# A change to a kernel

A Trainium2 kernel in raw Bass. Each change is traced through the code before it is run; then its result is given, and at the end why.

## The inputs

From the reference program:

~~~python
D_MODEL = 1024
BATCH = 1
SEQ = 512
DEPTH = 2
CHUNK = 64
N_MIXERS = 4
Q_BLOCK = 128
EPS = 1e-6
NEG_INF = -1e30
CONV_WIDTH = 3
MLA_HEADS = 16
MLA_Q_LORA = 256
MLA_KV_LORA = 256
MLA_NOPE = 64
MLA_ROPE = 32
MLA_V = 64
ROPE_THETA = 10000.0
GMLP_BLOCK = 128
GMLP_HALF = 2 * D_MODEL
GMLP_GROUPS = 8
GMLP_GC = GMLP_HALF // GMLP_GROUPS
SWA_WINDOW = 128
WIN_CHUNKS = SWA_WINDOW // CHUNK
WIN_KEYS = WIN_CHUNKS * CHUNK
SWA_Q_HEADS = 16
SWA_KV_HEADS = 4
SWA_GROUP = SWA_Q_HEADS // SWA_KV_HEADS
SWA_HD = 64
REL_BUCKETS = 32
REL_MAX_DIST = 128
FFN_HIDDEN = ((8 * D_MODEL + 3 * 256 - 1) // (3 * 256)) * 256
kernel_name = "hybrid_chunk_causal_interleaved_trunk"
_drawn_inputs = setup_inputs
def setup_inputs(seed: int = 0) -> dict:
    key = jax.random.key(seed)
    ks = iter(jax.random.split(key, 40))
    f32 = jnp.float32
    def w(shape, fan_in):
        return jax.random.normal(next(ks), shape, f32) * fan_in ** -0.5
    def gain(shape):
        return 1.0 + 0.05 * jax.random.normal(next(ks), shape, f32)
    na, nb, ncm, nd = (n_layers_of(m) for m in range(N_MIXERS))
    d = D_MODEL
    return {
        "x": jax.random.normal(next(ks), (BATCH, SEQ, d), f32),
        "norm_mix_g": gain((DEPTH, d)),
        "norm_ffn_g": gain((DEPTH, d)),
        "ffn_w_gate": w((DEPTH, d, FFN_HIDDEN), d),
        "ffn_w_up": w((DEPTH, d, FFN_HIDDEN), d),
        "ffn_w_down": w((DEPTH, FFN_HIDDEN, d), FFN_HIDDEN),
        "final_norm_g": gain((d,)),
        "rel_bias": 0.5 * jax.random.normal(next(ks), (REL_BUCKETS, SWA_Q_HEADS), f32),
        "conv_w_in": w((na, d, 3 * d), d),
        "conv_w": w((na, CONV_WIDTH, d), CONV_WIDTH),
        "conv_w_out": w((na, d, d), d),
        "mla_w_dq": w((nb, d, MLA_Q_LORA), d),
        "mla_q_norm_g": gain((nb, MLA_Q_LORA)),
        "mla_w_uq": w((nb, MLA_Q_LORA, MLA_HEADS * (MLA_NOPE + MLA_ROPE)), MLA_Q_LORA),
        "mla_w_dkv": w((nb, d, MLA_KV_LORA + MLA_ROPE), d),
        "mla_kv_norm_g": gain((nb, MLA_KV_LORA)),
        "mla_w_ukv": w((nb, MLA_KV_LORA, MLA_HEADS * (MLA_NOPE + MLA_V)), MLA_KV_LORA),
        "mla_w_o": w((nb, MLA_HEADS * MLA_V, d), MLA_HEADS * MLA_V),
        "gmlp_w_in": w((ncm, d, 2 * GMLP_HALF), d),
        "gmlp_ln_g": gain((ncm, GMLP_HALF)),
        "gmlp_ln_b": 0.02 * jax.random.normal(next(ks), (ncm, GMLP_HALF), f32),
        "gmlp_w_s": w((ncm, GMLP_GROUPS, GMLP_BLOCK, GMLP_BLOCK), GMLP_BLOCK),
        "gmlp_b_s": gain((ncm, GMLP_GROUPS, GMLP_BLOCK)),
        "gmlp_w_out": w((ncm, GMLP_HALF, d), GMLP_HALF),
        "swa_w_qkv": w((nd, d, (SWA_Q_HEADS + 2 * SWA_KV_HEADS) * SWA_HD), d),
        "swa_sinks": jax.random.normal(next(ks), (nd, SWA_Q_HEADS), f32),
        "swa_w_o": w((nd, SWA_Q_HEADS * SWA_HD, d), SWA_Q_HEADS * SWA_HD),
    }
def setup_inputs(seed=0):
    import zlib
    import numpy as np
    out = dict(_drawn_inputs(seed))
    spreads = {}
    factors = {'mla_q_norm_g': 8.0, 'mla_kv_norm_g': 8.0}
    for name, (base, spread) in spreads.items():
        noise = np.random.default_rng([zlib.crc32(name.encode()), seed]).standard_normal(out[name].shape)
        drawn = base * np.exp(spread * noise) if base else spread * noise
        out[name] = __import__('jax').numpy.asarray(drawn.astype(out[name].dtype))
    for name, factor in factors.items():
        out[name] = (out[name] * factor).astype(out[name].dtype)
    return out
~~~

## The kernel

This version passes the check below. Parts that the changes do not touch are left out, as marked.

~~~python
from contextlib import ExitStack
import concourse.bass as bass
from concourse import mybir
F32 = mybir.dt.float32
F32R = mybir.dt.float32r
ACT = mybir.ActivationFunctionType
ALU = mybir.AluOpType
ds = bass.ds
P = 128
EPS = 1e-6
X_BANK, X_BANKS = 3, 4
STAT_BANK = 7
OPS = 7
X_OF = [0, 1, 2, 3, 5, 4, 6]
def make_plan():
# ... lines 16 to 25 left out
    last, count = {}, {}
# ... lines 27 to 44 left out
    after, trigger = {}, -1
# ... lines 46 to 48 left out
    plan.update(slots=slots, prev_unit=prev_unit, nth=nth, prev_tile=prev_tile, after=after,
                units=len(slots), tiles=len(banks))
    return plan
def trunk_kernel(nc, w, consts, out):
    x_dram = w["x"].rearrange("b s d -> (b s) d")
    out_dram = out.rearrange("b s d -> (b s) d")
    S, D = x_dram.shape
    F = w["ffn_w_gate"].shape[2]
    DC = D // P
    FC = F // P
    TB = S // P
    HEADS, NOPE, ROPE, VD = 16, 64, 32, 64
# ... lines 61 to 72 left out
    at = 0
# ... lines 74 to 81 left out
    with ExitStack() as ctx:
# ... lines 83 to 86 left out
        def place(name, dims, dt, offset=None):
            size = 4
            for n in dims[1:]:
                size *= n
            size = -(-size // 32) * 32
            if offset is None:
                offset = cursor[0]
                cursor[0] += size
            assert offset + size <= ARENA
            return nc.alloc_sbuf_tensor_at(name, dims, dt, offset=base + offset), offset, offset + size
        xT, _, _ = place("xT", [P, DC, S], F32)
        hid_lo, HL, HL_END = place("hid_lo", [P, FC, S], F32R)
        hid_hi, HID, HID_END = place("hid_hi", [P, FC, S], F32R)
        xg_hi, XG, _ = place("xg_hi", [P, DC, S], F32R)
        xg_lo, _, XG_END = place("xg_lo", [P, DC, S], F32R)
        wgt, WH, e = place("wgt", [P, 2, 4, 1024], F32R)
        wgt_hi, wgt_lo, WL = wgt[:, 0], wgt[:, 1], (WH + e) // 2
        raw, RAW, _ = place("raw", [P, 4, 1024], F32)
        inv, INV, _ = place("inv", [P, S], F32)
        sq, SQ, _ = place("sq", [P, S], F32)
        sq_sum, SQ_SUM, _ = place("sq_sum", [P, S], F32)
        ident_t, _, _ = place("ident", [P, P], F32)
        ident = ident_t[:, :]
        mean_r, _, _ = place("mean", [P, P], F32R)
        mean = mean_r[:, :].bitcast(F32)
        sum_hi, _, _ = place("sum_hi", [P, S], F32R, SQ)
        sum_lo, _, _ = place("sum_lo", [P, S], F32R, SQ_SUM)
        gain, _, _ = place("gain", [P, G_ROWS], F32)
        small, _, _ = place("small", [P, 64], F32)
        _, TMP, TMP_END = place("tmp_region", [P, 3848], F32)
        c_r, _, e = place("c_r", [P, S], F32, TMP)
        x_r, _, e = place("x_r", [P, S], F32, e)
        z, _, e = place("z", [P, S + 2], F32, e)
        cv, _, e = place("cv", [P, S], F32, e)
        y, _, e = place("y", [P, S], F32, e)
        N = S // 2
        x_op, _, e = place("x_op", [P, 2, DC // 2, OPS, N], F32R, XG_END - 8 * DC // 2 * OPS * N)
        x_op_hi, x_op_lo = x_op[:, 0], x_op[:, 1]
        assert e == XG_END
        stage, _, _ = place("stage", [P, OPS + 1, N], F32, HL + DC * S * 4)
        hid, _, _ = place("hid", [P, FC, S], F32, HL)
        pair_raw, _, _ = place("pair_raw", [P, 2, DC, 2 * P], F32, RAW)
        op_w_hi, _, _ = place("op_w_hi", [P, 8, S], F32R, WH)
        op_w_lo, _, _ = place("op_w_lo", [P, 8, S], F32R, WL)
        w_sum, _, e = place("w_sum", [P, 4, S], F32, TMP)
        gate_u2, _, e2 = place("gate_u2", [P, 5, N], F32, e)
        gate, u2 = gate_u2[:, 0:4, :], gate_u2[:, 4, :]
        w_u3, _, e2 = place("w_u3", [P, 2, N], F32, e2)
        s1, _, _ = place("s1", [P, N], F32, WH + OPS * S * 4)
        assert e2 <= TMP_END
        res, _, _ = place("res", [P, S], F32, e)
        h, _, _ = place("h", [P, S], F32, TMP + 3 * S * 4)
        rope_s, _, e = place("rope_s", [P, S], F32, TMP + LC * S * 4)
        k_rope, _, e = place("k_rope", [P, S], F32, e)
        inv_lat, _, e = place("inv_lat", [P, S], F32, e)
        w_rope, _, e = place("w_rope", [P, DC, 2 * ROPE], F32, e)
        assert e <= TMP_END
        lat_square, _, _ = place("lat_square", [P, LC, S], F32, TMP)
        lat_sum_lo, _, e = place("lat_sum_lo", [P, S], F32R, TMP)
        lat_sum_hi, _, _ = place("lat_sum_hi", [P, S], F32R, e)
        lat_eps, _, _ = place("lat_eps", [P, S], F32, SQ)
        lat_mean, _, _ = place("lat_mean", [P, S], F32, SQ_SUM)
        x_nat, _, _ = place("x_nat", [P, TB, D], F32, HID)
        gain_rows, _, _ = place("gain_rows", [P, P], F32, HL)
        LAT = DC
        FREE_HI, FREE_LO = HID + (LAT + 2 * LC) * S * 4, HL + (LAT + 2 * LC) * S * 4
        k_T, _, e = place("k_T", [P, HEADS, S], F32, XG)
        assert e <= XG_END
        q_even, _, _ = place("q_even", [P, PAIRS, S], F32, HID)
        q_odd, _, _ = place("q_odd", [P, PAIRS, S], F32, HL)
        q_Ts = [q_even, q_odd]
        v_nat, _, e = place("v_nat", [P, TB, HEADS * VD], F32, FREE_HI)
        mask, _, e = place("mask", [P, S], F32, e)
        q_sin, _, e = place("q_sin", [P, S], F32, e)
        assert e <= HID_END
        prob, _, e = place("prob", [P, 2, L_COLS], F32, FREE_LO)
        c_kv, _, e2 = place("c_kv", [P, LC, S], F32, e)
        c_q, _, e2 = place("c_q", [P, LC, S], F32, e2)
        q_cos, _, e2 = place("q_cos", [P, S], F32, e2)
        assert e2 <= HL_END
        k_own, _, e2 = place("k_own", [P, S], F32, FREE_LO)
        k_other, _, e2 = place("k_other", [P, S], F32, e2)
        assert e2 <= e
        q_turned, _, _ = place("q_turned", [P, 2, 2, S], F32, TMP)
        prob_T, _, e = place("prob_T", [P, 1, L_COLS], F32, e)
        prob_T2, _, e3 = place("prob_T2", [P, 1, L_COLS], F32, TMP + (5 * S + 8) * 4)
        prob_Ts = [prob_T, prob_T2]
        assert e <= HL_END and e3 <= TMP_END
        KP = FC // 2
        UNITS = [(0, 2), (2, 2), (4, 2), (6, 2), (8, 2), (10, 1)]
        GROUPS_K = [(0, 4), (4, 4), (8, 3)]
        GROUP_UNITS = (2, 4, 6)
# ... lines 179 to 196 stand in the diff
        low, sums, rec = (small[:, 8 * n:8 * n + 8].rearrange("p (b j) -> p b j", b=2) for n in range(3))
        inv_col, minus_inv = small[:, 0:TB], small[:, 4:4 + TB]
        ss_right, ss_left, part_c = small[:, 8:8 + TB], small[:, 16:16 + TB], small[:, 24:24 + TB]
        root_c, inv_c = small[:, 32:32 + TB], small[:, 40:40 + TB]
        ps = ctx.enter_context(nc.psum_tensor("ps", [P, 8, 512], F32))
        def sem(name):
            return ctx.enter_context(nc.semaphore(name))
        ident_in, tables_in, mix_in, gain_in = sem("ident_in"), sem("tables_in"), sem("mix_in"), sem("gain_in")
# ... lines 205 to 211 left out
        x_hi, x_lo = sem("x_hi"), sem("x_lo")
        sq_zero, sq_new, sq_added = sem("sq_zero"), sem("sq_new"), sem("sq_added")
# ... lines 214 to 222 left out
        dw_hi, dw_lo, dw_used = sem("dw_hi"), sem("dw_lo"), sem("dw_used")
        dx_sum, dx_hi, dx_lo = sem("dx_sum"), sem("dx_hi"), sem("dx_lo")
# ... lines 225 to 232 stand in the diff
        s1_done, s1_read, w_u3_done, c12_done = sem("s1_done"), sem("s1_read"), sem("w_u3_done"), sem("c12_done")
        c11_done, u2_done, u2_full = sem("c11_done"), sem("u2_done"), sem("u2_full")
# ... lines 235 to 250 left out
        passed = {e.engine: sem(f"passed_{n}") for n, e in (("sp", nc.sync), ("pool", nc.gpsimd), ("dve", nc.vector))}
        def wait(eng, semaphore, value):
            if isinstance(value, int) and value <= 0:
                return
            eng.wait_ge(semaphore, value)
# ... lines 256 to 263 left out
        w_dkv, w_ukv, w_o = chunked(w["mla_w_dkv"][0]), chunked(w["mla_w_ukv"][0]), chunked(w["mla_w_o"][0])
        gates = [chunked(w["ffn_w_gate"][l]) for l in range(2)]
# ... lines 266 to 271 stand in the diff
            ("sum", "chain", 4, True, (2, 3), 1, inv_col),
            ("sum", "chain", 0, False, (0, 1), 1, minus_inv),
# ... lines 274 to 278 left out
        LAST_P = OPS - 1
        UNIT_ORDER = list(range(36)) + [36, 39, 37, 40, 38, 41]
        UNIT_NO = {n: i + 1 for i, n in enumerate(UNIT_ORDER)}
        def hid_block(name, g):
            k0, n = GROUPS_K[g]
            odd, half = {"A11": (0, 0), "A12": (1, 0), "A21": (0, 1), "A22": (1, 1)}[name]
            return hid[:, 2 * k0 + odd:2 * (k0 + n):2, half * N:(half + 1) * N]
        def sum_block(g):
            k0, n = GROUPS_K[g]
# ... lines 288 to 299 stand in the diff
        W_NS, USED_NS, SUM_NS, X_NS = 42, 41, 12, 21
        def w_buffer(buffer, u):
# ... lines 302 to 308 left out
            return chain_rest[:, k0 - 8:k0 - 8 + n, :]
        def w_slot(n, part):
            pos, u = divmod(n, 6)
            k0, count = UNITS[u]
# ... lines 313 to 315 left out
        def down_w_hi(eng, l, n):
            pos, u = divmod(n, 6)
            buffer = PRODUCTS[pos][1]
            turn = sum(1 for q in range(pos + 1) if PRODUCTS[q][1] == buffer)
            if turn == 1:
                eng.wait_ge({"chain": chain_in, "side": side_in, "own": own_in}[buffer][u // 2], 32 * (l + 1))
            elif buffer == "chain":
                eng.wait_ge(chain_added[u // 2], 32 * (3 * l + turn - 1))
            else:
                eng.wait_ge(side_added[u // 2], 32 * (l + 1))
            if pos == LAST_P and u >= 3:
                eng.wait_ge(dw_lo, W_NS * l + UNIT_NO[29])
            elif n >= 4:
                eng.wait_ge(dw_used, USED_NS * l + n - 3)
            nc.scalar.activation(w_slot(n, 0), w_buffer(buffer, u), ACT.Copy).then_inc(dw_hi, 1)
        def down_w_lo(eng, l, n):
            pos, u = divmod(n, 6)
            eng.wait_ge(dw_hi, W_NS * l + UNIT_NO[n])
            nc.vector.tensor_tensor(w_slot(n, 1), w_buffer(PRODUCTS[pos][1], u), w_slot(n, 0).bitcast(F32),
                                    ALU.subtract).then_inc(dw_lo, 1)
        def down_x_sum(eng, l, pos, g):
            if PRODUCTS[pos][0] != "sum":
                return
            if pos == 1:
                eng.wait_ge(op_used, 2 * OPS * PAIRS_F * (l + 1))
                eng.wait_ge(h_new, PAIRS_F * l + sum(GROUPS_K[g]))
                a, b, op = hid_block("A21", g), hid_block("A22", g), ALU.subtract
            else:
                eng.wait_ge(dx_lo, X_NS * l + 3 * (pos - 1) + g + 1)
                a, b, op = {2: (sum_block(g), hid_block("A11", g), ALU.subtract),
                            3: (hid_block("A12", g), sum_block(g), ALU.add),
                            4: (hid_block("A11", g), hid_block("A21", g), ALU.subtract)}[pos]
            nc.vector.tensor_tensor(sum_block(g), a, b, op).then_inc(dx_sum, 1)
        def down_x_hi(eng, l, pos, g):
            if pos == 0:
# ... lines 351 to 366 stand in the diff
                return conv_in[:, :, ds(i * P + (1, 2, 0)[u] * D, P)], DC, P
            if name in ("conv_out", "mla_out"):
# ... lines 369 to 452 left out
        def chunk_products(name, i, u, ks, ready, ready0, bank=None):
# ... lines 454 to 474 left out
        def first_two(name, ready, ready0, norm=None):
            chunk_products(name, 0, 0, early, ready, ready0)
            at = 4 if norm == 2 else 2
            chunk_products(name, 0, 1, early[:at], ready, ready0)
            if norm is not None:
                statistic(norm)
            chunk_products(name, 0, 1, early[at:], ready, ready0)
            chunk_products(name, 0, 0, late, ready, ready0)
# ... lines 483 to 491 stand in the diff
            nc.tensor.matmul(ps[:, STAT_BANK, :], mean_r[:, :], hi[:, :], start=True, stop=False)
# ... lines 493 to 502 stand in the diff
            if n % 2:
                nc.scalar.preload_act_table_set("natural_log_exp_and_others")
# ... lines 505 to 507 left out
            nc.scalar.activation(inv[:, :], ps[:, STAT_BANK, :], ACT.Ln, bias=small[:, 48:49]).then_inc(log_done, 1)
            eng.wait_ge(log_done, n + 1)
            nc.scalar.activation(inv[:, :], inv[:, :], ACT.Exp, scale=-0.5).then_inc(inv_ready, 1)
# ... lines 511 to 513 left out
        def v_count(n):
            return n + 1 - (n + 1) // TB
        PAIRS_F = FC // 2
# ... lines 517 to 558 left out
        def _(sp):
# ... lines 560 to 563 left out
            sp.dma_start(ident, consts[:, 0:P]).then_inc(ident_in, 16)
# ... lines 565 to 567 left out
            load_unit(sp, "conv_in", 0, 1)
            load_x(2)
            load_x(3)
            def load_group(l, i, par):
                if isinstance(i, int):
                    sp.wait_ge(w_lo, U0[("conv_out", "mla_out")[l]] + 6 + 2 * par)
                else:
                    wait_apart(sp, op_lo, op_no(l, i, par, 0) - OPS)
                m = (gates, ups)[par][l]
                sp.dma_start(pair_raw[:, par, :, :], m[:, :, ds(i * (2 * P), 2 * P)]).then_inc(pair_in[par], 16)
            def load_down(l):
                for u in range(6):
                    if u % 2 == 0:
# ... lines 581 to 589 stand in the diff
                    sp.dma_start(w_buffer("own", u), down_rows(l, u, 1, 0)).then_inc(own_in[u // 2], 16)
            def spread_rope(g):
                sp.wait_ge(q_rot, g + 1)
                for k in range(GROUP):
                    hd = GROUP * g + k
                    first = (NOPE, 0)[hd % 2]
                    for n in range(2):
                        sp.dma_start(q_Ts[hd % 2][first + n * ROPE:first + (n + 1) * ROPE, hd // 2, :],
                                     q_turned[k * ROPE:(k + 1) * ROPE, g % 2, n, :]).then_inc(q_rope_in[hd // 2], 16)
            for name in shape:
                ub, n = shape[name][0:2]
                if name == "q_up":
                    sp.wait_ge(w_used, U0["latent"] + 2 * LC + 1)
                    sp.wait_ge(k_rope_done, 1)
                    for par in range(2):
                        rows_to = slice(NOPE, P) if par == 0 else slice(0, 2 * ROPE)
                        sp.dma_start(k_T[rows_to, par::2, :],
                                     k_rope[NOPE:P, :].unsqueeze(1).broadcast_to([2 * ROPE, PAIRS, S])).then_inc(k_rope_in, 16)
# ... lines 608 to 640 left out
        def _(pool):
# ... lines 642 to 695 left out
            def down_sums(l):
                for pos, buffer, odd, half in ((1, "chain", 0, 1), (2, "chain", 1, 1), (4, "side", 0, 1), (6, "chain", 1, 0)):
                    if pos == 6 and l:
                        pool.dma_start(gain_row[:, :], w["final_norm_g"].unsqueeze(0).broadcast_to([P, D])
                                       ).then_inc(gain_row_in, 16)
                    for u in range(6):
# ... lines 702 to 710 stand in the diff
                if hd % 2 and 3 <= hd // 2 < 7:
                    o_weights_lo(hd // 2 - 3)
# ... lines 713 to 716 left out
        def _(sc):
# ... lines 718 to 722 left out
            nc.scalar.activation(small[:, 56:57], small[:, 48:49], ACT.Copy)
            sc.wait_ge(gain_ready, 1)
            def x_hi_of(m):
                sc.wait_ge(x_turned, m + 1)
                nc.scalar.activation(xg_hi[:, m, :], ps[:, X_BANK + m % X_BANKS, :], ACT.Copy,
                                     scale=gain[:, rows["mix0"] + m:rows["mix0"] + m + 1]).then_inc(x_hi, 1)
# ... lines 729 to 776 left out
            def out_body(name, i):
                l = int(name == "mla_out")
                for u in range(4):
# ... lines 780 to 784 left out
                    at = (0, 5)[m % 2]
                    nc.scalar.activation(stage[:, at:at + 2, :], xT[:, m, :].rearrange("p (a s) -> p a s", a=2), ACT.Copy,
                                         scale=gain[:, rows[f"ffn{l}"] + m:rows[f"ffn{l}"] + m + 1]).then_inc(xg_new, 1)
# ... lines 788 to 803 left out
            def ffn(l, n_root):
# ... lines 805 to 827 left out
                def down_group():
# ... lines 829 to 832 left out
                    nc.scalar.activation(s1[:, :], ps[:, 4, 0:N], ACT.Copy).then_inc(s1_done, 1)
                    sc.wait_ge(op_used, op0 + 2)
# ... lines 835 to 837 left out
                    sc.wait_ge(gate_new, PAIRS_F * l + i + 1)
                    nc.scalar.activation(gate, gate, ACT.Silu).then_inc(act_done, 1)
                    down_x_hi(sc, l, 0, 1)
                    sc.wait_ge(op_used, op0 + 4)
                    down_w_hi(sc, l, 1)
                    sc.wait_ge(op_used, op0 + 6)
                    down_w_hi(sc, l, 2)
                    sc.wait_ge(op_used, op0 + OPS)
                    sc.wait_ge(c11_done, g + 1)
                    down_w_hi(sc, l, 3)
                for par in range(2):
                    group(0, par, first=True)
                with sc.Fori(1, PAIRS_F - 1) as i:
                    for par in range(2):
# ... lines 852 to 924 stand in the diff
                sc.wait_ge(w_used, U0["latent"] + (LC + 1) * k + c + 1)
                if k:
                    sc.wait_ge(stat_done, 4)
                nc.scalar.activation(lat_square[:, c, :], ps[:, (LC + 1) * k + c, :], ACT.Square).then_inc(lat_sq, 1)
            def latent_rows(k):
# ... lines 930 to 932 left out
                nc.scalar.activation(inv_lat[:, :], inv_lat[:, :], ACT.Exp, scale=-0.5).then_inc(inv_ready, 1)
            def latent_hi(k, g):
                for c in range(LC):
# ... lines 936 to 938 left out
                    nc.scalar.activation(hid_hi[:, LAT + n, :], src, ACT.Copy,
# ... lines 940 to 945 stand in the diff
            for c in range(LC):
# ... lines 947 to 954 left out
            nc.scalar.activation(lat_sum_hi[:, :], lat_square[:, 0, :], ACT.Copy).then_inc(sum_hi_done, 1)
# ... lines 956 to 1023 left out
            out_body("mla_out", 0)
            out_body("mla_out", 1)
# ... lines 1026 to 1043 stand in the diff
                nc.scalar.activation(o_nat[:, t, S:D], o_nat[:, t, S:D], ACT.Copy,
                                     scale=inv_c[:, t:t + 1]).then_inc(out_final[1], 1)
        @block.vector
        def _(ve):
# ... lines 1048 to 1052 left out
            for m in range(DC):
                ve.wait_ge(x_hi, m + 1)
                nc.vector.scalar_tensor_tensor(xg_lo[:, m, :], ps[:, X_BANK + m % X_BANKS, :],
                                               gain[:, rows["mix0"] + m:rows["mix0"] + m + 1],
                                               xg_hi[:, m, :].bitcast(F32), ALU.mult, ALU.subtract).then_inc(x_lo, 1)
# ... lines 1058 to 1190 left out
            def ffn(l, n_inv):
                def group(i, par, first=False, last=False):
# ... lines 1193 to 1197 left out
                    to = pair if par else gate
# ... lines 1199 to 1252 left out
                    if par:
                        wait(ve, act_done, i + (PAIRS_F * l + 1))
                        nc.vector.tensor_tensor(pair, pair, gate, ALU.mult).then_inc(h_new, 1)
                    else:
                        wide_gate = gate.rearrange("p (a h) n -> p a (h n)", a=2)
                        nc.vector.tensor_tensor(wide_gate, wide_gate, inv[:, :].unsqueeze(1).broadcast_to([P, 2, S]),
                                                ALU.mult).then_inc(gate_new, 1)
                for par in range(2):
                    group(0, par, first=True)
                with ve.Fori(1, PAIRS_F - 1) as i:
                    for par in range(2):
                        group(i, par)
                for par in range(2):
                    group(PAIRS_F - 1, par, last=True)
# ... lines 1267 to 1273 stand in the diff
                for a in tiles:
                    t = ts[a]
                    if pos == LAST_P:
                        ve.wait_ge(tile_done, 2 * l + a + 1)
# ... lines 1278 to 1285 stand in the diff
                spread = sq_sum[:, :].rearrange("p (t f) -> p t f", t=TB)
                nc.vector.tensor_tensor(spread, inv[:, :].rearrange("p (t f) -> p t f", t=TB),
                                        ident.unsqueeze(1).broadcast_to([P, TB, P]), ALU.mult).then_inc(inv_spread, 1)
# ... lines 1289 to 1326 stand in the diff
                                               xm_hi[:, m, :].bitcast(F32), ALU.mult, ALU.subtract).then_inc(x_lo, 1)
            ffn(0, 1)
# ... lines 1329 to 1347 stand in the diff
                if n % TB == TB - 1:
                    ve.wait_ge(w_used, U0["kv_up"] + 2 * (n // TB) + 2)
                else:
                    ve.wait_ge(v_prod, v_count(n))
                nc.vector.tensor_copy(v_nat[:, n % TB, (n // TB) * 512:(n // TB + 1) * 512],
                                      ps[:, 4 + n % 3, :]).then_inc(v_out, 1)
            def add_squares(k):
                ve.wait_ge(lat_sq, LC * (k + 1))
                nc.vector.tensor_tensor(lat_square[:, 0, :], lat_square[:, 0, :], lat_square[:, 1, :],
                                        ALU.add).then_inc(lat_added, 1)
            def latent_mean(k):
                ve.wait_ge(stat_done, 4 + k)
                nc.vector.scalar_tensor_tensor(lat_mean[:, :], ps[:, STAT_BANK, :], float(D // LORA), lat_eps[:, :], ALU.mult,
                                               ALU.add).then_inc(ms_done, 1)
# ... lines 1362 to 1437 left out
            def row_low(hd, ns=(0, 1, 2, 3)):
# ... lines 1439 to 1441 left out
                for n in ns:
# ... lines 1443 to 1446 left out
                    bank, col = {3: (0, 0), 1: (2, 0), 2: (1, 0), 0: (1, 384)}[j]
# ... lines 1448 to 1503 left out
            def finish_early(t):
                ve.wait_ge(root_of, t + 1)
                nc.vector.reciprocal(inv_c[:, t:t + 1], root_c[:, t:t + 1]).then_inc(inv_of, 1)
                ve.wait_ge(inv_of, t + 1)
# ... lines 1508 to 1514 stand in the diff
            for t in (0, 1):
                finish_early(t)
            for t in (2, 3):
                add_product(1, LAST_P, (t - 2,))
                ve.wait_ge(added, 8 + 7 + t - 2)
                nc.vector.tensor_tensor(gained[:, :], o_nat[:, t, 0:S], gain_row[:, 0:S], ALU.mult).then_inc(gained_done, 1)
# ... lines 1521 to 1524 left out
                nc.vector.tensor_scalar(o_nat[:, t, 0:S], gained[:, :], inv_c[:, t:t + 1], None,
                                        ALU.mult).then_inc(out_final[0], 1)
        @block.tensor
        def _(pe):
# ... lines 1529 to 1617 left out
            def seven_product(l, i, par, p, ks, first=False, last=False):
                bank, half = ((0, 0), (2, 0), (1, 1) if first else (0, 0), (2, 1), (1, 0), (3, 1), (3, 0))[p]
# ... lines 1620 to 1665 left out
            def seven_phase(l, norm):
# ... lines 1667 to 1678 left out
                for p in range(4, OPS):
                    seven_product(l, 0, 0, p, quarters, True)
                for p in range(OPS):
                    if p == 5:
                        pe.wait_ge(inv_ready, ROOT[norm] + 1)
                    seven_product(l, 0, 1, p, quarters)
                with pe.Fori(1, PAIRS_F - 1) as i:
                    for par in range(2):
                        for p in range(OPS):
                            seven_product(l, i, par, p, quarters)
                for par in range(2):
                    for p in range(OPS):
# ... lines 1691 to 1699 stand in the diff
            def down_term(pos, u, k, a):
                n = 6 * pos + u
# ... lines 1702 to 1708 stand in the diff
                nc.tensor.matmul(acc, xh, wl, start=False, stop=False, skip_group_check=not new)
                return nc.tensor.matmul(acc, xl, wh, start=False, stop=k == KP - 1, skip_group_check=not new)
            def down_ready(l, pos, u, k):
                if k == UNITS[u][0]:
                    pe.wait_ge(dw_lo, W_NS * l + UNIT_NO[6 * pos + u])
                if k % 4 == 0:
                    pe.wait_ge(dx_lo, X_NS * l + 3 * pos + k // 4 + 1)
# ... lines 1716 to 1722 stand in the diff
                if tiles[-1] == TB - 1:
                    ins.then_inc(back_turned, 1)
            def down(l):
                for pos in range(LAST_P):
                    if pos == 1:
                        pe.wait_ge(h_new, PAIRS_F * (l + 1))
                    elif pos >= 2:
                        pe.wait_ge(added, 8 * l + pos - 1)
                    for u, (k0, n) in enumerate(UNITS):
                        for k in range(k0, k0 + n):
                            down_ready(l, pos, u, k)
# ... lines 1734 to 1742 stand in the diff
                        for k in range(k0, k0 + n):
                            if a == 0:
                                down_ready(l, LAST_P, u, k)
                            ins = down_term(LAST_P, u, k, a)
                        if u == 5:
                            ins.then_inc(tile_done, 1)
                        elif a == 1:
                            ins.then_inc(dw_used, 1)
                        if l == 0:
                            after_last(a, u)
            def after_last(a, u):
                if a == 0 and u in (2, 3, 4, 5):
                    turn_back(u - 2, (0, 1, 2, 3))
                if a == 1 and u == 0:
                    pe.wait_ge(added, LAST_P)
                if a == 1 and u in (0, 1, 2, 3):
                    turn_back(4 + u, (0, 1))
                if a == 1 and u == 4:
                    pe.wait_ge(added, LAST_P + 1)
# ... lines 1762 to 1787 left out
            def rope_tile():
                tile_wait(pe, "latent", 0, LC)
                pe.wait_ge(w_lo, U0["latent"] + LC + 1)
                for k in range(DC):
                    for n in range(2):
                        p0, tok = (NOPE, 0)[n], slice(n * N, (n + 1) * N)
# ... lines 1794 to 1812 left out
            def q_tile(g, t):
# ... lines 1814 to 1824 left out
                for c in range(LC):
                    at = 3 * c + (2, 0, 1)[t]
# ... lines 1827 to 1830 left out
            def logits(hd):
# ... lines 1832 to 1834 left out
                for n, js in enumerate(((3,), (1,), (2, 0))):
                    if hd:
                        pe.wait_ge(s_read, 3 * (hd - 1) + n + 1)
                    for j in js:
                        W = (j + 1) * P
                        bank, col = {3: (0, 0), 1: (2, 0), 2: (1, 0), 0: (1, 384)}[j]
# ... lines 1841 to 1844 left out
            for half in range(2):
# ... lines 1846 to 1869 left out
                for b in range(TB):
# ... lines 1871 to 1875 left out
                    tok = slice(b * P, (b + 1) * P)
# ... lines 1877 to 1887 left out
            def turn(hd):
# ... lines 1889 to 1892 left out
                for bs in ((0,), (2,), (1, 3)):
                    for b in bs:
                        bank, col = {0: (3, 0), 2: (5, 0), 1: (4, 0), 3: (4, 384)}[b]
# ... lines 1896 to 1961 left out
def shape_constants(seq, rope_dim, theta=10000.0):
    import numpy as np
    ident = np.eye(P, dtype=np.float32)
# ... lines 1965 to 1993 left out
~~~

## The check

Each version is built for the chip and then run in the instruction-level simulator with its race detector on. The run must end, and the outputs must be finite and agree with the reference within bounds. A version can fail by a data race, a semaphore race, a deadlock, NaN or inf, wrong values, a read of memory that it has not written, or a refusal by the build. The simulator fills memory that was never written with NaN and refuses most reads of bytes that still belong to an earlier tile.

## Change 1, to the kernel above

~~~diff
--- before.py
+++ after.py
@@ -179,18 +179,15 @@
         assert sum(n for _, n in UNITS) == KP == sum(n for _, n in GROUPS_K)
         x_in_hid, _, e = place("x_in_hid", [P, 2, 2, 4, N], F32R, HID)
         side, SIDE, e = place("side", [P, KP, S], F32, e)
-        x_in_side, _, _ = place("x_in_side", [P, 2, 2, 4, N], F32R, SIDE)
         w_in_side, _, e2 = place("w_in_side", [P, 2, 5, S], F32R, SIDE)
         assert e2 <= e
-        x_third, _, e = place("x_third", [P, 2, 3, N], F32R, e)
-        assert e == XG
-        o_nat, _, e = place("o_nat", [P, TB, D], F32, e)
+        o_nat, _, e = place("o_nat", [P, TB, D], F32, XG)
         x_sum, _, e = place("x_sum", [P, KP, N], F32, e)
         gain_row, _, e = place("gain_row", [P, D], F32, e)
         assert e <= XG_END
         xm_hi, _, _ = place("xm_hi", [P, DC, S], F32R, HL)
-        x_in_x, _, _ = place("x_in_x", [P, 2, 2, 4, N], F32R, 0)
         chain_rest, _, e = place("chain_rest", [P, 3, S], F32, TMP)
+        sq_back = chain_rest
         x_front, _, e = place("x_front", [P, 2, 3, N], F32R, e)
         gained, _, e = place("gained", [P, S], F32, e)
         assert e <= TMP_END
@@ -225,8 +222,8 @@
         h_turned, h_copied, tile_done = sem("h_turned"), sem("h_copied"), sem("tile_done")
         added, squared, part_done, gained_done = sem("added"), sem("squared"), sem("part_done"), sem("gained_done")
         root_of, inv_of = sem("root_of"), sem("inv_of")
-        h_new, back_turned, sums_spread = sem("h_new"), sem("back_turned"), sem("sums_spread")
-        x_back, sums_added = sem("x_back"), sem("sums_added")
+        h_new, back_turned, back_squared = sem("h_new"), sem("back_turned"), sem("back_squared")
+        x_back = sem("x_back")
         xg_new, t_new, x_op_split, x_op_done = sem("xg_new"), sem("t_new"), sem("x_op_split"), sem("x_op_done")
         pair_in = [sem("pair_in_gate"), sem("pair_in_up")]
         sum_done, sum_ve, op_hi, op_lo, op_used = sem("sum_done"), sem("sum_ve"), sem("op_hi"), sem("op_lo"), sem("op_used")
@@ -266,6 +263,8 @@
         ups = [chunked(w["ffn_w_up"][l]) for l in range(2)]
         downs = [chunked(w["ffn_w_down"][l]) for l in range(2)]
         EVERY = (0, 1)
+        def last_square(i):
+            return gained[:, :] if i == DC - 1 else sq_back[:, i - 4, :]
         BACK, BACK_BANK = [4, 5, 6, 7, 0, 1, 2, 3], [2, 3, 4, 5, 6, 7, 2, 3]
         PRODUCTS = [
             ("A11", "chain", 0, True, (0, 1), 0, inv_col),
@@ -288,12 +287,8 @@
             return x_sum[:, k0:k0 + n, :]
         def x_source(pos, g):
             return sum_block(g) if PRODUCTS[pos][0] == "sum" else hid_block(PRODUCTS[pos][0], g)
-        def x_slot(pos, g):
-            if g == 2:
-                return (x_front, x_third)[pos % 2]
-            if pos == 1:
-                return x_in_side[:, g]
-            return (x_in_hid, x_in_x)[pos % 2][:, g]
+        def x_slot(g):
+            return x_front if g == 2 else x_in_hid[:, g]
         def down_rows(l, u, odd, half):
             k0, n = UNITS[u]
             return downs[l][:, 2 * k0 + odd:2 * (k0 + n):2, half * S:(half + 1) * S]
@@ -351,16 +346,12 @@
                 eng.wait_ge(h_new, PAIRS_F * l + sum(GROUPS_K[g]))
             elif PRODUCTS[pos][0] == "sum":
                 eng.wait_ge(dx_sum, SUM_NS * l + 3 * (pos - 1) + g + 1)
-            if pos == 1:
-                eng.wait_ge(op_used, 2 * OPS * PAIRS_F * (l + 1))
-            elif pos == 3 and g < 2:
-                eng.wait_ge(h_turned, DC * (l + 1))
-            elif pos >= 2:
-                eng.wait_ge(dw_used, USED_NS * l + 6 * (pos - 2) + GROUP_UNITS[g])
-            nc.scalar.activation(x_slot(pos, g)[:, 0], x_source(pos, g), ACT.Copy).then_inc(dx_hi, 1)
+            if pos:
+                eng.wait_ge(dw_used, USED_NS * l + 6 * (pos - 1) + GROUP_UNITS[g])
+            nc.scalar.activation(x_slot(g)[:, 0], x_source(pos, g), ACT.Copy).then_inc(dx_hi, 1)
         def down_x_lo(eng, l, pos, g):
             eng.wait_ge(dx_hi, X_NS * l + 3 * pos + g + 1)
-            nc.vector.tensor_tensor(x_slot(pos, g)[:, 1], x_source(pos, g), x_slot(pos, g)[:, 0].bitcast(F32),
+            nc.vector.tensor_tensor(x_slot(g)[:, 1], x_source(pos, g), x_slot(g)[:, 0].bitcast(F32),
                                     ALU.subtract).then_inc(dx_lo, 1)
         def source(name, i, u):
             if name == "conv_in":
@@ -483,9 +474,9 @@
             chunk_products(name, 0, 1, late, ready, ready0)
         X_POOL = DC - 3
         def squares_before(n):
-            return (0, X_POOL, X_POOL + DC, X_POOL + DC, X_POOL + 2 * DC)[n]
+            return (0, X_POOL, X_POOL + DC, X_POOL + 2 * DC, X_POOL + 3 * DC)[n]
         ROOT = {0: 0, 1: 1, 2: 2, 3: 5, 4: 6}
-        SQ_NEW = [X_POOL, X_POOL + DC - 1]
+        SQ_NEW = [X_POOL, X_POOL + DC + 2]
         def mean_rows(part):
             nc.tensor.matmul(ps[:, STAT_BANK, :], mean[:, :], part, start=True, stop=True).then_inc(stat_done, 1)
         def mean_of_parts(hi, lo):
@@ -493,10 +484,7 @@
             nc.tensor.matmul(ps[:, STAT_BANK, :], mean_r[:, :], lo[:, :], start=False, stop=True).then_inc(stat_done, 1)
         def statistic(norm):
             pe = nc.tensor
-            if norm == 2:
-                pe.wait_ge(sums_spread, 1)
-            else:
-                pe.wait_ge(sq_added, squares_before(norm + 1))
+            pe.wait_ge(sq_added, squares_before(norm + 1))
             pe.wait_ge(inv_ready, ROOT[norm])
             mean_rows(sq_sum[:, :])
         def norm_rows(eng, n):
@@ -581,9 +569,7 @@
                         sp.wait_ge(op_lo, op_no(l, PAIRS_F - 1, 1, 0) + (0, OPS, OPS)[u // 2])
                     sp.dma_start(w_buffer("chain", u), down_rows(l, u, 0, 0)).then_inc(chain_in[u // 2], 16)
                 sp.wait_ge(op_used, 2 * OPS * PAIRS_F * (l + 1))
-                for u in (4, 5, 0, 1, 2, 3):
-                    if u in (0, 2):
-                        sp.wait_ge(dw_used, USED_NS * l + 6 + u + 2)
+                for u in range(6):
                     sp.dma_start(w_buffer("side", u), down_rows(l, u, 1, 1)).then_inc(side_in[u // 2], 16)
                 for u in range(6):
                     sp.wait_ge(dx_sum, SUM_NS * l + 9 + (1, 1, 2, 2, 3, 3)[u])
@@ -702,9 +688,22 @@
                         pool.wait_ge(dw_lo, W_NS * l + UNIT_NO[6 * (2 if pos == 6 else pos - 1) + u])
                         pool.dma_start(w_buffer(buffer, u), down_rows(l, u, odd, half), accum_op=ALU.add
                                        ).then_inc({"chain": chain_added, "side": side_added}[buffer][u // 2], 16)
+            def back_squares():
+                count, made = squares_before(2), X_POOL + DC - 1
+                for i in range(4):
+                    pool.wait_ge(x_back, i + 1)
+                    to = sq if i else sq_sum
+                    if i:
+                        pool.wait_ge(sq_added, count + i)
+                    nc.gpsimd.tensor_tensor(to[:, :], xT[:, BACK[i], :], xT[:, BACK[i], :],
+                                            ALU.mult).then_inc(sq_new if i else sq_added, 1)
+                    if i:
+                        pool.wait_ge(sq_new, made + i)
+                        nc.gpsimd.tensor_tensor(sq_sum[:, :], sq_sum[:, :], sq[:, :], ALU.add).then_inc(sq_added, 1)
             weight_sums(0, 0, 0)
             ffn(0)
             down_sums(0)
+            back_squares()
             latents(pool)
             for hd in range(HEADS):
                 normalise(hd)
@@ -852,73 +851,59 @@
                         group(i, par)
                 group(PAIRS_F - 1, 0)
                 down_group()
-            def copy_h(l, m):
-                sc.wait_ge(h_turned, DC * l + m + 1)
+            def copy_h(m):
+                sc.wait_ge(h_turned, m + 1)
                 nc.scalar.activation(o_nat[:, :, m * P:(m + 1) * P], ps[:, 2 + m % 2, :].rearrange("p (t f) -> p t f", t=TB),
                                      ACT.Copy).then_inc(h_copied, 1)
-            def square_half(l, t, half):
-                wait(sc, squared, 2 * TB * l + TB * (1 - half) + t)
+            def square_half(t, half):
+                wait(sc, squared, TB * (1 - half) + t)
                 to = (ss_left, ss_right)[half]
                 nc.scalar.activation(sq[:, :], o_nat[:, t, half * S:(half + 1) * S], ACT.Square,
                                      accum_out=to[:, t:t + 1]).then_inc(squared, 1)
             def down(l):
-                copy_h(l, 0)
-                copy_h(l, 1)
+                if l:
+                    copy_h(0)
+                    copy_h(1)
                 down_x_hi(sc, l, 0, 2)
-                down_w_hi(sc, l, 4)
-                down_x_hi(sc, l, 1, 0)
-                copy_h(l, 2)
-                copy_h(l, 3)
-                down_w_hi(sc, l, 5)
-                copy_h(l, 4)
-                copy_h(l, 5)
-                down_w_hi(sc, l, 6)
-                down_x_hi(sc, l, 1, 1)
-                copy_h(l, 6)
-                copy_h(l, 7)
-                down_w_hi(sc, l, 7)
-                down_x_hi(sc, l, 1, 2)
-                for n in range(8, 36):
+                for n in range(4, 36):
                     pos, r = divmod(n, 6)
+                    if l and n in (5, 6, 7):
+                        copy_h(2 * n - 8)
+                        copy_h(2 * n - 7)
                     down_w_hi(sc, l, n)
-                    if r in (2, 4):
-                        down_x_hi(sc, l, pos + 1, r // 2 - 1)
-                    if r == 0:
-                        down_x_hi(sc, l, pos, 2)
-                    if n in (32, 35):
+                    if r == 5:
+                        down_x_hi(sc, l, pos + 1, 0)
+                    if r in (1, 3) and pos:
+                        down_x_hi(sc, l, pos, (r + 1) // 2)
+                    if l and n in (32, 35):
                         ts = PRODUCTS[(3, 4)[n == 35]][4]
                         sc.wait_ge(added, 8 * l + (4, 5)[n == 35])
                         for t in ts:
-                            square_half(l, t, 1)
+                            square_half(t, 1)
                 for n in UNIT_ORDER[36:]:
                     down_w_hi(sc, l, n)
-                    if n == 36:
-                        down_x_hi(sc, l, LAST_P, 2)
+                    if n in (37, 38):
+                        down_x_hi(sc, l, LAST_P, n - 36)
             def back_hi(i):
                 m = BACK[i]
+                sc.wait_ge(x_back, i + 1)
                 sc.wait_ge(dx_lo, X_NS)
-                nc.scalar.activation(xm_hi[:, m, :], ps[:, BACK_BANK[i], :], ACT.Copy,
+                nc.scalar.activation(xm_hi[:, m, :], xT[:, m, :], ACT.Copy,
                                      scale=gain[:, rows["mix1"] + m:rows["mix1"] + m + 1]).then_inc(x_hi, 1)
-            def back_copy(i):
-                sc.wait_ge(back_turned, i + 1)
-                nc.scalar.activation(xT[:, BACK[i], :], ps[:, BACK_BANK[i], :], ACT.Copy).then_inc(x_back, 1)
+            def back_square(i):
+                nc.scalar.activation(last_square(i), xT[:, BACK[i], :], ACT.Square).then_inc(back_squared, 1)
             ffn(0, 1)
             down(0)
             for i in range(4):
-                back_copy(i)
                 back_hi(i)
-            sc.wait_ge(added, 6)
-            for t in (0, 1):
-                square_half(0, t, 0)
             for u in range(2):
                 sc.wait_ge(dw_used, 36 + u + 1)
                 unit_hi(sc, "latent", 0, u)
-            sc.wait_ge(added, 7)
-            square_half(0, 2, 0)
             for i in range(4, DC):
-                back_copy(i)
                 back_hi(i)
-            square_half(0, 3, 0)
+            sc.wait_ge(dw_lo, W_NS)
+            for i in range(4, DC):
+                back_square(i)
             sc.wait_ge(tile_done, 2)
             unit_hi(sc, "latent", 0, 2)
             def square(k, c):
@@ -940,6 +925,7 @@
                                          scale=gain[:, rows[g] + c:rows[g] + c + 1]).then_inc(lat_hi, 1)
             nc.scalar.preload_act_table_set("natural_log_exp_and_others")
             unit_hi(sc, "latent", 0, 3)
+            sc.wait_ge(sq_added, squares_before(3))
             for c in range(LC):
                 square(0, c)
             norm_rows(sc, 2)
@@ -1026,18 +1012,18 @@
             ffn(1, 5)
             def root(t):
                 sc.wait_ge(part_done, 1)
-                sc.wait_ge(squared, 3 * TB + t + 1)
+                sc.wait_ge(squared, TB + t + 1)
                 nc.scalar.activation(root_c[:, t:t + 1], ss_left[:, t:t + 1], ACT.Sqrt, scale=1.0 / D,
                                      bias=part_c[:, t:t + 1]).then_inc(root_of, 1)
             down(1)
             sc.wait_ge(added, 8 + 6)
             for t in (0, 1):
-                square_half(1, t, 0)
+                square_half(t, 0)
             for t in (0, 1):
                 root(t)
             for t in (2, 3):
                 sc.wait_ge(added, 8 + 7 + t - 2)
-                square_half(1, t, 0)
+                square_half(t, 0)
                 root(t)
                 sc.wait_ge(inv_of, t + 1)
                 sc.wait_ge(gained_done, t - 1)
@@ -1267,7 +1253,8 @@
             def add_product(l, pos, tiles=EVERY):
                 _, _, bank, _, ts, half, scale = PRODUCTS[pos]
                 if pos == 0:
-                    ve.wait_ge(h_copied, DC * (l + 1))
+                    if l:
+                        ve.wait_ge(h_copied, DC)
                     ve.wait_ge(inv_picked, 2 * l + 2)
                 else:
                     ve.wait_ge(added, 8 * l + pos)
@@ -1278,8 +1265,11 @@
                     else:
                         ve.wait_ge(dw_used, USED_NS * l + 6 * (pos + 1))
                     out_half = o_nat[:, t, half * S:(half + 1) * S]
-                    ins = nc.vector.scalar_tensor_tensor(out_half, ps[:, bank + a, :], scale[:, t:t + 1], out_half,
-                                                         ALU.mult, ALU.add)
+                    if l == 0 and pos in (0, 1, 2, LAST_P):
+                        ins = nc.vector.tensor_scalar(out_half, ps[:, bank + a, :], scale[:, t:t + 1], None, ALU.mult)
+                    else:
+                        ins = nc.vector.scalar_tensor_tensor(out_half, ps[:, bank + a, :], scale[:, t:t + 1], out_half,
+                                                             ALU.mult, ALU.add)
                 ins.then_inc(added, 1)
             def down(l):
                 down_w_lo(ve, l, 2)
@@ -1289,38 +1279,32 @@
                 down_w_lo(ve, l, 3)
                 ve.wait_ge(inv_spread, l + 1)
                 nc.vector.reduce_sum(inv_col, spread, axis=mybir.AxisListType.X).then_inc(inv_picked, 1)
-                down_x_sum(ve, l, 1, 0)
                 down_x_lo(ve, l, 0, 2)
-                down_w_lo(ve, l, 4)
-                down_x_lo(ve, l, 1, 0)
                 ve.wait_ge(inv_picked, 2 * l + 1)
                 nc.vector.tensor_scalar(minus_inv, inv_col, -1.0, None, ALU.mult).then_inc(inv_picked, 1)
-                down_x_sum(ve, l, 1, 1)
-                down_w_lo(ve, l, 5)
-                down_x_sum(ve, l, 1, 2)
-                down_w_lo(ve, l, 6)
-                down_x_lo(ve, l, 1, 1)
-                down_w_lo(ve, l, 7)
-                down_x_lo(ve, l, 1, 2)
-                down_x_sum(ve, l, 2, 0)
-                for n in range(8, 36):
+                for n in range(4, 36):
                     pos, r = divmod(n, 6)
                     down_w_lo(ve, l, n)
-                    if r == 0:
-                        down_x_lo(ve, l, pos, 2)
-                    if r in (1, 3, 5):
-                        down_x_sum(ve, l, pos + 1, r // 2)
-                    if r in (2, 4):
-                        down_x_lo(ve, l, pos + 1, r // 2 - 1)
-                    if r == 3:
+                    if r == 4:
+                        down_x_sum(ve, l, pos + 1, 0)
+                    if r == 5:
+                        down_x_lo(ve, l, pos + 1, 0)
+                    if r in (0, 2):
+                        down_x_sum(ve, l, pos, r // 2 + 1)
+                    if r in (1, 3) and pos:
+                        down_x_lo(ve, l, pos, (r + 1) // 2)
+                    if r == 3 and pos:
                         add_product(l, pos - 1)
                 for n in UNIT_ORDER[36:]:
                     down_w_lo(ve, l, n)
-                    if n == 36:
-                        down_x_lo(ve, l, LAST_P, 2)
+                    if n in (37, 38):
+                        down_x_lo(ve, l, LAST_P, n - 36)
+            def back_add(i):
+                m = BACK[i]
+                ve.wait_ge(back_turned, i + 1)
+                nc.vector.tensor_tensor(xT[:, m, :], ps[:, BACK_BANK[i], :], xT[:, m, :], ALU.add).then_inc(x_back, 1)
             def back_lo(i):
                 m = BACK[i]
-                ve.wait_ge(x_back, i + 1)
                 ve.wait_ge(x_hi, DC + i + 1)
                 nc.vector.scalar_tensor_tensor(xg_lo[:, m, :], xT[:, m, :],
                                                gain[:, rows["mix1"] + m:rows["mix1"] + m + 1],
@@ -1329,19 +1313,21 @@
             down(0)
             add_product(0, 5)
             for i in range(4):
+                back_add(i)
+            for i in range(4):
                 back_lo(i)
             for u in range(2):
                 unit_lo(ve, "latent", 0, u)
             for a in EVERY:
                 add_product(0, LAST_P, (a,))
             for i in range(4, DC):
+                back_add(i)
+            for i in range(4, DC):
                 back_lo(i)
-            total = small[:, 24:24 + TB]
-            ve.wait_ge(squared, 2 * TB)
-            nc.vector.tensor_tensor(total, ss_left, ss_right, ALU.add).then_inc(sums_added, 1)
-            ve.wait_ge(sums_added, 1)
-            nc.vector.tensor_tensor(sq_sum[:, :].rearrange("p (t f) -> p t f", t=TB), ident.unsqueeze(1).broadcast_to([P, TB, P]),
-                                    total.unsqueeze(2).broadcast_to([P, TB, P]), ALU.mult).then_inc(sums_spread, 1)
+            for i in range(4, DC):
+                ve.wait_ge(back_squared, i - 3)
+                ve.wait_ge(sq_added, squares_before(2) + i)
+                nc.vector.tensor_tensor(sq_sum[:, :], sq_sum[:, :], last_square(i), ALU.add).then_inc(sq_added, 1)
             unit_lo(ve, "latent", 0, 2)
             L0, B0 = U0["latent"], T0["latent"]
             def v_copy(n):
@@ -1508,7 +1494,7 @@
                 nc.vector.scalar_tensor_tensor(o_nat[:, t, :], o_nat[:, t, :], inv_c[:, t:t + 1], gain_row[:, :],
                                                ALU.mult, ALU.mult).then_inc(out_final[0], 1)
             add_product(1, 5)
-            ve.wait_ge(squared, 3 * TB)
+            ve.wait_ge(squared, TB)
             nc.vector.tensor_scalar(part_c, ss_right, 1.0 / D, EPS, ALU.mult, ALU.add).then_inc(part_done, 1)
             for t in (2, 3):
                 nc.vector.tensor_tensor(o_nat[:, t, S:D], o_nat[:, t, S:D], gain_row[:, S:D], ALU.mult).then_inc(gained_done, 1)
@@ -1691,9 +1677,9 @@
                         seven_product(l, PAIRS_F - 1, par, p, quarters, last=par == 1)
                 pe.wait_ge(set_read, group_no(l, PAIRS_F - 1, 0) + 1)
             seven_phase(0, 1)
-            def turn_h(l, m):
+            def turn_h(m):
                 if m >= 2:
-                    pe.wait_ge(h_copied, DC * l + m - 1)
+                    pe.wait_ge(h_copied, m - 1)
                 for t in range(TB):
                     ins = nc.tensor.transpose(ps[:, 2 + m % 2, t * P:(t + 1) * P], xT[:, m, t * P:(t + 1) * P], ident)
                 ins.then_inc(h_turned, 1)
@@ -1702,7 +1688,7 @@
                 _, _, bank, new, _, _, _ = PRODUCTS[pos]
                 g = min(k // 4, 2)
                 tok, at = slice(a * P, (a + 1) * P), k - GROUPS_K[g][0]
-                xh, xl = (x_slot(pos, g)[:, part, at, tok] for part in range(2))
+                xh, xl = (x_slot(g)[:, part, at, tok] for part in range(2))
                 wh, wl = (w_slot(n, part)[:, k - UNITS[u][0], :] for part in range(2))
                 acc = ps[:, bank + a, :]
                 nc.tensor.matmul(acc, xh, wh, start=new and k == 0, stop=False, skip_group_check=not new)
@@ -1716,7 +1702,6 @@
             def turn_back(i, tiles):
                 m, bank = BACK[i], BACK_BANK[i]
                 if i >= 6:
-                    pe.wait_ge(x_hi, DC + i - 5)
                     pe.wait_ge(x_back, i - 5)
                 for t in tiles:
                     ins = nc.tensor.transpose(ps[:, bank, t * P:(t + 1) * P], o_nat[:, t, m * P:(m + 1) * P], ident)
@@ -1734,9 +1719,9 @@
                             for a in EVERY:
                                 ins = down_term(pos, u, k, a)
                         ins.then_inc(dw_used, 1)
-                        if pos == 0 and u < 4:
-                            turn_h(l, 2 * u)
-                            turn_h(l, 2 * u + 1)
+                        if l and pos == 0 and u < 4:
+                            turn_h(2 * u)
+                            turn_h(2 * u + 1)
                 pe.wait_ge(added, 8 * l + LAST_P - 1)
                 for a in EVERY:
                     for u, (k0, n) in enumerate(UNITS):
~~~

### Trace

1. Hunks in order.
- Places: `x_in_side`, `x_third`, `x_in_x` go. `o_nat` is put at `XG`, `sq_back` names `chain_rest`.
- Semaphores: `sums_spread` and `sums_added` go, `back_squared` comes.
- `last_square`; `x_slot(g)` with one buffer per group.
- `down_x_hi/lo`: new `dw_used` bound.
- `squares_before`, `SQ_NEW`, `statistic(2)`.
- SP: side loads in plain order without `dw_used` waits.
- Pool: `back_squares` on `sq`, `sq_sum`.
- ACT: `copy_h` only for l=1, new split schedule, `back_hi` from `xT`, `back_square`.
- DVE: first-touch `tensor_scalar`, new schedule, `back_add`, four sums.
- PE: `turn_h` only for l=1, `turn_back` drops the `x_hi` wait.

2. Places. HID holds 22*2048 = 45056 bytes. `x_in_hid` takes 16384 and `side` 22528, so 6144 remain, exactly the old `x_third`. `XG` is therefore the same address for `o_nat`. `x_op` is 57344 bytes ending at XG_END, so it reaches 24576 below XG, into `side`. SP loads side after `op_used` reaches `2 * OPS * PAIRS_F * (l + 1)`, which closes that overlap. The removed waits guarded only `x_in_side`.

3. Is an x slot overwritten too soon? `down_x_hi(pos, g)` waits for `6 * (pos - 1) + GROUP_UNITS[g]`. For pos 1, g 0 that is 2: units 0 and 1 of pos 0, k 0 to 3, both `a`. For pos 6, g 2 it is 36, the end of pos 5. Each increment sits on the unit's last matmul, and the Trainium skill's tensor-engine page says matmuls complete in program order. Closed.

4. Does the single buffering deadlock? First trips: ACT n=5 does w_hi(5) (used ≥ 2), then x_hi(1,0) (used ≥ 2, `dx_sum` ≥ 1). DVE made that sum at n=4 and does x_lo(1,0) at n=5. PE unit 6 needs `dx_lo` ≥ 4, satisfied. ACT n=7: w_hi needs 4, x_hi(1,1) needs 4 and `dx_sum` ≥ 2, made at DVE n=6. ACT n=9: x_hi(1,2) needs 6, as w_hi(9) does. PE unit 8 needs `dx_lo` ≥ 5 and unit 10 needs 6.

5. Middle: n=22 makes sum (4,0), n=23 splits it, n=24 and 26 make (4,1) and (4,2). The latter need `dx_lo` ≥ 11 and 12, from n=19 and 21. `add_product(pos-1)` at r=3 needs `6 * pos` units used, for example 24 at n=27; w_hi(27) already waited for 24. PE pos 5 needs `added` ≥ 4, given by that call. Last: x_hi(6,0) at n=35 needs 32; x_hi(6,1) after 37 needs 34; x_hi(6,2) after 38 needs 36. PE reaches these with weights already split. No cycle. Counts are 21 `dx_lo` and 12 `dx_sum`, as the constants say.

6. Layer 1 `copy_h`: 0,1 first, then n=5 copies 2,3, n=6 copies 4,5, n=7 copies 6,7. PE after unit 1 needs `h_copied` ≥ 1, 2; after unit 2 needs 3, 4; after unit 3 needs 5, 6. ACT n=5 needs only `h_turned` 3, 4, after unit 1. `add_product(1, 0)` waits for 8. Semaphores start at zero for l=1 because l=0 never uses them. `turn_h` is guarded by `l` too. Closed.

7. Is `o_nat` read before it is written at l=0? The direct writes are pos 0, 1, 2 and 6. Printed tuples give pos 1 as tiles (2,3), half 1, and pos 2 as (0,1), half 1. The `A11` tuple gives pos 0 as (0,1), half 0. Pos 6's row is left out, but the tail treats it as tiles 2,3 of half 0: `add_product(1, LAST_P, (t - 2,))`, then `o_nat[:, t, 0:S]`. Four distinct quarters. PE transposes half 1 after `added` ≥ 5. Half 0 tiles 0,1 follow `added` ≥ 6. `o_nat` now holds only the FFN term, and `back_add` adds the residual kept in `xT`; the removal of `x_in_x` at offset 0 is what keeps `xT` intact.

8. Back transposes. `turn_back(6)` reuses bank 2 after `x_back` ≥ 1. Does anything else still read that bank? `back_hi` now reads `xT`, so only `back_add` reads it; `x_back` covers it. DVE order is add 5, back_add 0 to 3, back_lo 0 to 3, unit_lo 0 and 1, then LAST. Back_add 0 to 3 need only PE's a=0 pass. PE a=1 unit 0 needs `added` ≥ 6, already given. ACT unit_hi 0,1 need used 37, 38, given by PE units 0,1. After unit 4 PE needs `added` 7, reachable. No cycle. The final tile transposes are in left-out lines.

9. Square counts. X_POOL = 5. Before norm 2 `sq_added` is 13 and `sq_new` is 12. Pool i=0 writes `sq_sum`, giving 14. i=1 waits 14, makes `sq_new` 13 = made+1, adds to 15. i=3 leaves `sq_new` 15 and `sq_added` 17. DVE i=4 waits 13+4 = 17, then 18, 19, 20, ending at 21 = `squares_before(3)`. SQ_NEW[1] = 15 and norm 3's goal is 29. The two engines' increments do not mix: DVE begins only at 17. Each Pool read-after-write has a semaphore, as the GPSIMD page of the Trainium skill demands.

10. Does Pool overwrite `sq_sum` while DVE still reduces `spread`? Pool waits `x_back` ≥ 1, incremented on DVE long after `inv_picked`. ACT's `square_half` no longer writes `sq` at l=0. `squared` at l=1 now runs 0 to 4 for half 1, then 4+t; `root` waits TB+t+1. Consistent.

11. `sq_back` is 6144 bytes at TMP over `chain_rest`. ACT waits `dw_lo` ≥ W_NS, the last read of the chain. `lat_square` covers its first 4096 bytes; the added wait `squares_before(3)` precedes `square(0, c)`. `gained` starts at TMP+12288, past `x_front` and past `w_rope` (10240 to 12288), ending 14336, clear of both. `rope_s` at 4096 to 6144 overlays square i=6. Its writer is left out; it may be DVE's rope product, but the printed lines do not show it.

12. Could the statistic collide in bank 7? `back_add(5)` reads it, and `statistic(2)` waits 21, after every back_add. PE needs nothing from itself meanwhile: DVE needs `back_squared`, and ACT needs `x_back` 8 and `dw_lo`. Pool's later `latents` wait only on `x_back` ≤ 4. `back_add` has one PSUM and one SBUF input, legal on Vector.

13. Every printed count balances and every reused buffer has an ordering wait. The riskiest new access is the set of squares on the TMP region. `sc.wait_ge(dw_lo, W_NS)` and `sc.wait_ge(sq_added, squares_before(3))` close its printed neighbours. What remains is the hidden `rope_s` writer, a possible data race. The forecast is a pass.

Verdict before the run: it passes the check (chance of passing: 82 in 100).

### Result

The version passed the check. It also gave the right result on a Trainium2 chip.

## Why change 1 passed

A near version failed with a data race:

~~~text
RaceCondition: Single-core race (core 0)
WRITE(sq_back_112) without proper synchronization with prior op WRITE(mask_98) that updates tables_in to 16, but this WRITE only waited on tables_in >= 0. The prior op is SDMA packets on SWDGE queue 0 (qPoolDynamic) engines 0,1,2,3,4,5,6,7,8,9,10,11,12,13,14,15 (#29 on engine 0).
Prior Instruction I-552 :  PL DMACopy wait:S[tile_done]>=2 out=[dt.float32@mask_98_set:[[512, 128], [1, 512]]] in=[dt.float32@constants_set+128:[[2688, 128], [1, 512]]] queue=qPoolDynamic mode=Copy oob_is_err=True cce_op=AluOpType.bypass single_packet=False ant_dge_precooked=False  update:S[tables_in]+=16
[cut]
~~~

From that version to this one:

~~~diff
--- before.py
+++ after.py
@@ -182,7 +182,5 @@
         w_in_side, _, e2 = place("w_in_side", [P, 2, 5, S], F32R, SIDE)
         assert e2 <= e
-        sq_back, _, e = place("sq_back", [P, 3, S], F32, e)
-        assert e == XG
-        o_nat, _, e = place("o_nat", [P, TB, D], F32, e)
+        o_nat, _, e = place("o_nat", [P, TB, D], F32, XG)
         x_sum, _, e = place("x_sum", [P, KP, N], F32, e)
         gain_row, _, e = place("gain_row", [P, D], F32, e)
@@ -190,4 +188,5 @@
         xm_hi, _, _ = place("xm_hi", [P, DC, S], F32R, HL)
         chain_rest, _, e = place("chain_rest", [P, 3, S], F32, TMP)
+        sq_back = chain_rest
         x_front, _, e = place("x_front", [P, 2, 3, N], F32R, e)
         gained, _, e = place("gained", [P, S], F32, e)
@@ -903,4 +902,5 @@
             for i in range(4, DC):
                 back_hi(i)
+            sc.wait_ge(dw_lo, W_NS)
             for i in range(4, DC):
                 back_square(i)
@@ -926,4 +926,5 @@
             nc.scalar.preload_act_table_set("natural_log_exp_and_others")
             unit_hi(sc, "latent", 0, 3)
+            sc.wait_ge(sq_added, squares_before(3))
             for c in range(LC):
                 square(0, c)
~~~

The easiest break was the home of the last four back squares. `sq_back = chain_rest` puts three at TMP, and `last_square` sends the fourth to `gained`. Two added waits fence the TMP rows. `sc.wait_ge(dw_lo, W_NS)` holds the ACT writes until the last chain weight is split, so `chain_rest` is no longer read. `sc.wait_ge(sq_added, squares_before(3))` holds `square(0, c)`, whose `lat_square` covers the first 4096 bytes, until DVE has added all four (17 to 21).

The near version placed `sq_back` after `side`, at HID+38912 to HID+45056. `mask` sits after `v_nat`, at HID+40960 to HID+43008, exactly row 1 of that `sq_back`, the i = 5 square. The message names both: the Pool DMA into `mask` waited for `tile_done` ≥ 2, and the `sq_back` write had waited for no `tables_in`. Nothing ordered ACT against that DMA. Moving the rows to TMP takes them off `mask`. The rule, from the message, is that two writes to the same bytes by a DMA and an engine need proper synchronization between them. The move without the two waits was not run.

The trace in hindsight. The forecast was right. Step 11 decided it, with step 9's counts: 13 + 4 on Pool gives 17, DVE ends at 21. Step 12 has a false phrase: "Pool's later `latents` wait only on `x_back` ≤ 4". Those waits stand in `back_squares`, as `pool.wait_ge(x_back, i + 1)` for i up to 3; the body of `latents` is left out. The finding on bank 7 does not need it. Step 9 says too much of the GPSIMD page: it asks for a wait where a Pool instruction reads partitions that a different core wrote in the preceding one, and here each core reads back its own partitions. The waits are there all the same, so the finding stands. Steps 11 and 13 left the `rope_s` writer open, and step 11 guessed at DVE; the pass settles it for the simulator's race detector, and the correct chip result is separate evidence. Step 8 left the last tile transposes to unseen lines. The trace never set the new square buffer against its rejected place under `mask`, which it could not know.

To carry over. When scratch rows move onto a region with several owners, list every buffer over those bytes, DMA-loaded tables such as `mask` included, and find the wait after the last earlier reader and before the next writer.
